# A change to a kernel

A Trainium2 kernel in raw Bass. Each change is traced through the code before it is run; then its result is given, and at the end why.

## The inputs

From the reference program:

~~~python
D_MODEL = 1024
BATCH = 1
SEQ = 512
DEPTH = 1
DEC_BATCH = 1
DEC_SEQ = 64
PAST_LEN = 256
CHUNK = 64
HEAD_DIM = 64
A_HEADS = 8
A_KV_HEADS = 2
A_GROUP = A_HEADS // A_KV_HEADS
WINDOW = 128
WIN_CHUNKS = WINDOW // CHUNK
B_HEADS = 8
FOX_BLOCK = 128
ROPE_THETA = 10000.0
ATTN_SCALE = HEAD_DIM ** -0.5
A_Q = A_HEADS * HEAD_DIM
A_KV = A_KV_HEADS * HEAD_DIM
B_W = B_HEADS * HEAD_DIM
IN_COLS = A_Q + 2 * A_KV + 3 * B_W + B_HEADS + 2 * D_MODEL
PEER_HEADS = 8
N_SUBKEYS = 128
N_EXPERTS = N_SUBKEYS * N_SUBKEYS
PEER_TOPK = 16
PEER_KEY_DIM = 256
PEER_HALF = PEER_KEY_DIM // 2
PEER_BLOCK = 128
RMS_EPS = 1e-6
FGATE_BIAS_INIT = 3.0
kernel_name = 'hybrid_swa_fox_peer_stream_step'
_drawn_inputs = setup_inputs
def setup_inputs(seed: int = 0) -> dict:
    key = jax.random.key(seed)
    ks = jax.random.split(key, 20)
    f32 = jnp.float32
    def nrm(k, shape, scale):
        return jax.random.normal(k, shape, f32) * scale
    swa_rows = min(WINDOW, PAST_LEN)
    return {
        'x_prompt': nrm(ks[0], (BATCH, SEQ, D_MODEL), 1.0),
        'x_sample': nrm(ks[1], (DEC_BATCH, DEC_SEQ, D_MODEL), 1.0),
        'cache_swa_k': nrm(ks[2], (DEPTH, DEC_BATCH, swa_rows, A_KV_HEADS, HEAD_DIM), 1.0),
        'cache_swa_v': nrm(ks[3], (DEPTH, DEC_BATCH, swa_rows, A_KV_HEADS, HEAD_DIM), 1.0),
        'cache_fox_k': nrm(ks[4], (DEPTH, DEC_BATCH, PAST_LEN, B_HEADS, HEAD_DIM), 1.0),
        'cache_fox_v': nrm(ks[5], (DEPTH, DEC_BATCH, PAST_LEN, B_HEADS, HEAD_DIM), 1.0),
        'cache_fox_logf': jax.nn.log_sigmoid(FGATE_BIAS_INIT + nrm(ks[6], (DEPTH, DEC_BATCH, PAST_LEN, B_HEADS), 0.5)),
        'g_mix': 1.0 + nrm(ks[7], (DEPTH, D_MODEL), 0.02),
        'w_in': nrm(ks[8], (DEPTH, D_MODEL, IN_COLS), D_MODEL ** -0.5),
        'b_fgate': FGATE_BIAS_INIT + nrm(ks[9], (DEPTH, B_HEADS), 0.1),
        'sinks': nrm(ks[10], (DEPTH, A_HEADS), 0.5),
        'w_a_out': nrm(ks[11], (DEPTH, A_Q, D_MODEL), A_Q ** -0.5),
        'w_b_out': nrm(ks[12], (DEPTH, B_W, D_MODEL), B_W ** -0.5),
        'w_out': nrm(ks[13], (DEPTH, D_MODEL, D_MODEL), D_MODEL ** -0.5),
        'g_ffn': 1.0 + nrm(ks[14], (DEPTH, D_MODEL), 0.02),
        'w_pq': nrm(ks[15], (DEPTH, D_MODEL, PEER_HEADS * PEER_KEY_DIM), D_MODEL ** -0.5),
        'peer_sub_keys': nrm(ks[16], (DEPTH, PEER_HEADS, 2, N_SUBKEYS, PEER_HALF), PEER_HALF ** -0.5),
        'peer_u': nrm(ks[17], (DEPTH, N_EXPERTS, D_MODEL), D_MODEL ** -0.5),
        'peer_v': nrm(ks[18], (DEPTH, N_EXPERTS, D_MODEL), 0.2),
        'g_final': 1.0 + nrm(ks[19], (D_MODEL,), 0.02),
    }
def setup_inputs(seed=0):
    import zlib
    import numpy as np
    out = dict(_drawn_inputs(seed))
    spreads = {}
    factors = {'cache_fox_logf': 44.352, 'g_mix': 2.846, 'sinks': 64.0, 'g_ffn': 11.28, 'g_final': 7.998}
    for name, (base, spread) in spreads.items():
        noise = np.random.default_rng([zlib.crc32(name.encode()), seed]).standard_normal(out[name].shape)
        drawn = base * np.exp(spread * noise) if base else spread * noise
        out[name] = __import__('jax').numpy.asarray(drawn.astype(out[name].dtype))
    for name, factor in factors.items():
        out[name] = (out[name] * factor).astype(out[name].dtype)
    return out
~~~

## The kernel

This version passes the check below. Parts that the changes do not touch are left out, as marked.

~~~python
from contextlib import ExitStack
import numpy as np
import concourse.bass as bass
from concourse import mybir
ALU = mybir.AluOpType
ACT = mybir.ActivationFunctionType
AX_X = mybir.AxisListType.X
F32 = mybir.dt.float32
U32 = mybir.dt.uint32
P = 128
D = 1024
KC = D // P
SEQ, DEC, PAST = 512, 64, 256
HD = 64
HEADS = 8
KV = 2
GRP = HEADS // KV
WINDOW = 128
SCALE = HD ** -0.5
EPS = 1e-6
MASKED = -1e30
REPLACED = -3e38
TILES = 5
ROWS = [P, P, P, P, DEC]
PART = {"A": (0, 1), "B": (2, 3, 4)}
TOKENS = {"A": 256, "B": 320}
TOPK = 16
NSUB = 128
GROUP = TOPK
RING = 8
DIAGS = 4
GROUPS_A = 2 * HEADS
GROUPS = GROUPS_A + 2 * HEADS + HEADS // 2
UNROLLED = 22
PROJ = [("qa", 0), ("qa", 1), ("kv", 0), ("qb", 0), ("qb", 1), ("kb", 0), ("kb", 1), ("vb", 0), ("vb", 1)]
PC = 256
STAGED = ("qa", "kv", "qb", "kb")
VECTOR_SLOTS = (3, 7, 11, 15)
STAGES = 4
BANKS = 4
TRI = 896
C_IDENT, C_CAUSAL, C_FOLD, C_COS, C_SIN, C_IOTA, C_END = 0, 128, 256, 512, 672, 832, 848
def part_of(t):
    return "A" if t in PART["A"] else "B"
def column_of(t):
    return P * (t - PART[part_of(t)][0])
def group_place(g):
    if g < GROUPS_A:
        return g % 2, g // 2
    n = g - GROUPS_A
    return (2 + n // HEADS, n % HEADS) if n < 2 * HEADS else (4, 2 * (n - 2 * HEADS))
def slots_of_pe(g):
    return [j for j in range(GROUP) if g >= GROUPS_A or j not in VECTOR_SLOTS]
def pe_before(g):
    n = len(VECTOR_SLOTS)
    if isinstance(g, int) and g < GROUPS_A:
        return g * (GROUP - n)
    return g * GROUP - GROUPS_A * n
def branches(part):
    return [(t, br) for t in PART[part] for br in ("swa", "fox")]
def units(part):
    return [(t, br, h) for t, br in branches(part) for h in range(HEADS)]
def branch_number(t, br):
    return 2 * t + (br == "fox")
def unit_number(t, br, h):
    return branch_number(t, br) * HEADS + h
def attention_items(part):
    n = len(units(part))
    out = []
    for v in range(n + 2):
        out.append((("att", part, v), 1.0))
        if v >= 9 and (v - 9) % 8 == 0:
            out.append((("ytr",) + branches(part)[(v - 9) // 8], 1.0))
    return out
def merge_items(part):
    n = TOKENS[part]
    us = n * 4 / 2400
    out = [(("gate", part, m, w), us * (KC if w < 2 else KC // 2)) for m in range(KC) for w in range(4)]
    for q in range(4):
        for t in PART[part]:
            out.append((("wout", part, q, t), KC * 256 * 4 / 2400))
            if q == 3:
                out.append((("norm", 5 + t), 2.0))
    return out
def project_items(part):
    out, waiting = [], None
    for n, (c, half) in enumerate(PROJ):
        for t in PART[part]:
            out.append((("proj", n, t), KC * PC * 4 / 2400))
            if waiting:
                out.append((("tr",) + waiting, 0.5))
            last = half == 1 or c == "kv"
            waiting = (c, t) if last and c in STAGED else None
    return out
def select_items(g):
    return [("score", g), ("halves", g), ("sums", g), ("places", g), ("weights", g)]
def plan():
    before = [("norm", 0), ("norm", 1)]
    inserted = {4: [("norm", 2)], 8: [("norm", 3)], 11: [("norm", 4)], 14: [("forget", t) for t in range(TILES)],
                17: [("logf",)]}
    for n, (item, _) in enumerate(project_items("A")):
        before.append(item)
        before += inserted.get(n, [])
    before.append(("cumulate",))
    before += [i for i, _ in attention_items("A")]
    before += [i for i, _ in merge_items("A")]
    before += [("query", "A", 0, 0), ("query", "A", 0, 1)]
    before += select_items(0)
    rest = project_items("B") + attention_items("B") + merge_items("B")
    for h in range(HEADS):
        rest += [(("query", "B", h, p), KC * TOKENS["B"] * 4 / 2400) for p in range(2)]
        for g in (GROUPS_A + h, GROUPS_A + HEADS + h):
            rest += [(i, 0.4) for i in select_items(g)]
        if h % 2 == 0:
            rest.append((("even", h // 2), 0.4))
        else:
            rest += [(i, 0.4) for i in select_items(GROUPS_A + 2 * HEADS + h // 2)]
    slots = {}
    budget = 0.0
    for s in range(UNROLLED):
        front = []
        if s % 2 == 0 and s // 2 + 1 < HEADS:
            front = [(("query", "A", s // 2 + 1, p), KC * TOKENS["A"] * 4 / 2400) for p in range(2)]
        for j in range(2, GROUP):
            here = slots.setdefault((s, j), [])
            if 3 <= j < 13 and j % 2 and s + 1 < GROUPS_A:
                here.append(select_items(s + 1)[(j - 3) // 2])
            if s in (18, 19) and j == 4:
                here.append(("norm", 10 + s - 18))
            budget = min(budget + (1.75 if s <= GROUPS_A else 1.26), 3.0)
            while budget > 0 and (front or rest):
                if not front and rest[0][0][0] == "score" and (s, j) <= (GROUPS_A - 2, 11):
                    break
                item, cost = (front or rest).pop(0)
                here.append(item)
                budget -= cost
    slots.setdefault((UNROLLED - 1, GROUP - 1), []).extend(i for i, _ in rest)
    return before, slots
def jobs_of(item):
    kind = item[0]
    if kind == "norm" and item[1] < 10:
        return [("nt", item[1], 0), ("nt", item[1], 1)]
    if kind in ("proj", "forget", "tr", "gate", "wout", "query", "even", "score"):
        return [item]
    if kind == "cumulate":
        return [("cumulate", 0), ("cumulate", 1)]
    if kind == "ytr":
        return [item]
    if kind == "att":
        _, part, v = item
        us = units(part)
        out = []
        if v < len(us):
            out.append(("scores",) + us[v])
        if 0 <= v - 1 < len(us):
            out.append(("pt",) + us[v - 1])
        if 0 <= v - 2 < len(us):
            out.append(("values",) + us[v - 2])
        return out
    return []
def weight_piece(item):
    if item[0] == "gate":
        return ("gates", item[1], item[2]) if item[3] < 2 else ("branches", item[1], item[2])
    if item[0] == "wout":
        return ("wout", item[1], item[2])
    if item[0] == "query":
        return ("query", item[1], item[2])
    if item[0] == "proj":
        return ("proj", part_of(item[2]), item[1])
    return None
def layer(nc, x_prompt, x_sample, w_proj, w_forget, w_gates, w_branches, w_out, w_pq, sub_keys,
          g_mix, g_ffn, g_final, b_fgate, sinks, swa_kT, swa_k, swa_v, fox_kT, fox_v, fox_logf, consts, tri_d,
          peer_u, peer_v, y_prompt, y_sample, p_swa_k, p_swa_v, p_fox_k, p_fox_v, p_logf,
          s_swa_k, s_swa_v, s_fox_k, s_fox_v, s_logf):
    before, slots = plan()
    order = list(before)
    for s in range(UNROLLED):
        for j in range(GROUP):
            order += slots.get((s, j), [])
    finals = [("norm", 10 + t) for t in PART["B"]]
    jobs = {}
    for item in order:
        for job in jobs_of(item):
            jobs[job] = len(jobs)
    pieces, last_job = {}, {}
    for item in order:
        w = weight_piece(item)
        if w:
            pieces.setdefault(w, len(pieces))
            last_job[w] = jobs_of(item)[-1]
    selects = [i[1] for i in order if i[0] == "score"]
    select_number = {g: n for n, g in enumerate(selects)}
    plain = [g for g in selects if group_place(g)[0] != 4]
    paired = [g for g in selects if group_place(g)[0] == 4]
    staged = [(c, t) for part in "AB" for c in STAGED for t in PART[part]]
    staged_number = {key: n for n, key in enumerate(staged)}
    ropes = [i for i in order if i[0] == "proj" and PROJ[i[1]][0] in ("qa", "kv")]
    rope_number = {i: n for n, i in enumerate(ropes)}
    with ExitStack() as ctx:
        def sb(name, shape, dt=F32):
            return ctx.enter_context(nc.sbuf_tensor(name, shape, dt))
        def sem(name):
            return ctx.enter_context(nc.semaphore(name))
        qx = sb("qx", [P, 5120])
        qT = {"A": qx[:, 0:2048].rearrange("p (b n) -> p b n", b=8),
              "B": qx[:, 2048:4608].rearrange("p (b n) -> p b n", b=8)}
        x_part = {"A": qx[:, 0:2048].rearrange("p (t d) -> p t d", d=D),
                  "B": qx[:, 2048:5120].rearrange("p (t d) -> p t d", d=D)}
        hT = {"A": sb("hT_A", [P, KC, 256]), "B": sb("hT_B", [P, KC, 320])}
        kk = sb("kk", [P, 4032])
        kaT = kk[:, 0:512]
# ... lines 212 to 214 left out
        h2 = {"A": sb("h2_A", [P, 2, D]), "B": kk[:, 0:3072].rearrange("p (t d) -> p t d", d=D)}
# ... lines 216 to 218 left out
        cache_vb = sb("cache_vb", [P, 2, HEADS * HD])
        shared = sb("shared", [P, KC * 384])
        mixed = shared[:].rearrange("p (k n) -> p k n", k=KC)
        stage = shared[:, 0:STAGES * 512].rearrange("p (t d) -> p t d", d=512)
        rope_c, rope_s = shared[:, 2048:2048 + PC], shared[:, 2560:2560 + PC]
        u_ring = sb("u_ring", [P, RING, D])
        v_ring = sb("v_ring", [P, RING, D])
# ... lines 226 to 244 left out
        gates = sb("gates", [P, GROUPS * GROUP])
# ... lines 246 to 282 left out
        bank = [ctx.enter_context(nc.psum_tensor(f"bank{i}", [P, 512], F32)) for i in range(BANKS)]
        summed = [[ctx.enter_context(nc.psum_tensor(f"summed{a}{b}", [P, 512], F32)) for b in range(2)]
# ... lines 285 to 322 left out
        def bank_of(job):
            return bank[jobs[job] % BANKS]
        def full(eng, job):
            n = jobs[job]
            eng.wait_ge(bank_full[n % BANKS], n // BANKS + 1)
        def used(eng, job):
            n = jobs[job]
            eng.wait_ge(bank_used[n % BANKS], n // BANKS + 1)
        def release(job):
            return bank_used[jobs[job] % BANKS]
        def piece_ap(w):
            return w_ring[:, pieces[w] % 2, :]
        def x_of(t):
            return x_part[part_of(t)][:, t - PART[part_of(t)][0], :]
        def h2_of(t):
            return h2[part_of(t)][:, t - PART[part_of(t)][0], :]
        def key_span(t, br):
            if br == "swa":
                if t == 4:
                    return kaT_s, 0, [(P, cache_va[:, :]), (DEC, va[0:DEC, 4, :])]
                first = max(t - 1, 0)
                return kaT, P * first, [(P, va[:, i, :]) for i in range(first, t + 1)]
            if t == 4:
                return kbT_s, 0, [(P, cache_vb[:, 0, :]), (P, cache_vb[:, 1, :]), (DEC, vb[0:DEC, 4, :])]
            return kbT, 0, [(P, vb[:, i, :]) for i in range(t + 1)]
        def group_x(g, offset=None):
            return x_part["B"][:, offset, :] if offset is not None else x_of(group_place(g)[0])
        def group_h(g, offset=None):
            return h2["B"][:, offset, :] if offset is not None else h2_of(group_place(g)[0])
        def stage_stores(c, t):
            return int(c == "kb" or (c == "kv" and t >= 3))
        def stores_of_stage(b, upto=None):
            keys = [k for k, n in staged_number.items() if n % STAGES == b and (upto is None or n < upto)]
            return 16 * sum(stage_stores(*k) for k in keys)
        block = ctx.enter_context(nc.Block())
        @block.sync
        def _(sp):
            def load_x_tmp(t):
                if t >= 2:
                    sp.wait_ge(normed, t - 1)
                src = x_prompt[P * t:P * t + P, :] if t < 4 else x_sample
                sp.dma_start(x_tmp[0:ROWS[t], t % 2, :], src).then_inc(x_tmp_loaded[t % 2], 16)
            by_number = sorted(pieces, key=pieces.get)
            def load_piece(n):
                kind, part, i = by_number[n]
                if n >= 2:
                    full(sp, last_job[by_number[n - 2]])
                src = {"proj": w_proj, "gates": w_gates, "branches": w_branches, "wout": w_out, "query": w_pq}[kind][i]
                sp.dma_start(w_ring[:, n % 2, 0:src.shape[1]], src).then_inc(w_loaded[n % 2], 16)
            load_x_tmp(0)
            sp.dma_start(g_row[:], g_mix.partition_broadcast(P)).then_inc(g_loaded, 16)
            sp.dma_start(const[:], consts).then_inc(const_loaded, 16)
            load_x_tmp(1)
            load_piece(0)
            load_piece(1)
            load_x_tmp(2)
            load_piece(2)
            load_x_tmp(3)
            load_piece(3)
            load_x_tmp(4)
            sp.dma_start(w_f, w_forget).then_inc(cache_loaded, 16)
            for dst, src in ((bias_f[:], b_fgate.partition_broadcast(P)), (sink[:], sinks.partition_broadcast(P)),
                             (tri, tri_d), (cache_f[:], fox_logf), (kaT_s[:, 0:WINDOW], swa_kT),
                             (kbT_s[:, :, 0:PAST], fox_kT), (cache_va[:], swa_v), (cache_vb[:], fox_v)):
                sp.dma_start(dst, src).then_inc(cache_loaded, 16)
            for dst, src in ((s_swa_k, swa_k), (s_swa_v, swa_v)):
                sp.dma_start(dst[0:WINDOW - DEC, :], src[DEC:WINDOW, :]).then_inc(outputs_stored, 16)
            for n, w in enumerate(by_number):
                kind, part, i = w
                if n < 4:
                    continue
                load_piece(n)
                if n == len(PROJ):
                    sp.dma_start(keysT[:], sub_keys).then_inc(keys_loaded, 16)
                    sp.wait_ge(normed, 5)
                    sp.dma_start(g_row[:], g_ffn.partition_broadcast(P)).then_inc(g_loaded, 16)
                former, part = by_number[n - 1][0:2]
                if former == "branches" and by_number[n - 1][2] == KC - 1:
                    full(sp, ("gate", part, KC - 1, 3))
                    for t in PART[part]:
                        if t < 4:
                            sp.dma_start(x_of(t), x_prompt[P * t:P * t + P, :]).then_inc(x_loaded, 16)
                        else:
                            for half in range(2):
                                sp.dma_start(x_of(t)[DEC * half:DEC * half + DEC, :], x_sample).then_inc(x_loaded, 16)
                if w == ("query", "B", 0):
                    sp.wait_ge(normed, 10)
                    sp.dma_start(g_row[:], g_final.partition_broadcast(P)).then_inc(g_loaded, 16)
            for t in range(TILES):
                sp.wait_ge(normed, 11 + t)
                dst = y_prompt[P * t:P * t + P, :] if t < 4 else y_sample
                sp.dma_start(dst, h2_of(t)[0:ROWS[t], :]).then_inc(y_stored, 16)
            sp.wait_ge(y_stored, 16 * TILES)
        @block.gpsimd
        def _(pool):
            def copy_indices(g, dst, number, looped=False):
                nc.gpsimd.tensor_copy(dst, experts[:, bass.ds(g * GROUP, GROUP)]).then_inc(idx_copied, 1)
                pool.wait_ge(idx_copied, number)
                if looped:
                    pool.sem_inc(paced, 1)
            def gather(table, ring, landed, idx, j, looped):
                if looped:
                    pool.sem_inc(paced, 1)
                nc.gpsimd.indirect_dma_start(
                    ring[:, j % RING, :], None, table,
                    bass.IndirectOffsetOnAxis(idx[:, j:j + 1], 0)).then_inc(landed[j % RING], 16)
            def gather_u(g, par, j, looped=False):
                pool.wait_ge(u_free, g * GROUP + (j + 1))
                gather(peer_u, u_ring, u_landed, idx_u[:, par, :], j, looped)
            def gather_v(g, par, j, looped=False):
                if looped:
                    pool.wait_ge(v_free, pe_before(g) + (j + 1 - RING))
                elif g * GROUP + j >= RING:
                    g0, j0 = divmod(g * GROUP + j - RING, GROUP)
                    if j0 in slots_of_pe(g0):
                        pool.wait_ge(v_free, pe_before(g0) + slots_of_pe(g0).index(j0) + 1)
                    else:
                        pool.wait_ge(v_taken, len(VECTOR_SLOTS) * g0 + VECTOR_SLOTS.index(j0) + 1)
                gather(peer_v, v_ring, v_landed, idx_v[:, par, :], j, looped)
            for g in range(UNROLLED):
                pool.wait_ge(selected, select_number[g] + 1)
                copy_indices(g, idx_u[:, g % 2, :], max(2 * g, 1))
# ... lines 445 to 450 left out
            pool.wait_ge(selected, GROUPS)
            with pool.Fori(0, (GROUPS - UNROLLED) // 2) as p:
                for par in range(2):
                    g = p * 2 + (UNROLLED + par)
                    copy_indices(g, idx_u[:, par, :], g * 2, True)
                    copy_indices(g - 1, idx_v[:, 1 - par, :], g * 2 + 1, True)
# ... lines 457 to 464 left out
        def _(pe):
            def take_bank(job):
                n = jobs[job]
                if n >= BANKS:
                    pe.wait_ge(bank_used[n % BANKS], n // BANKS)
                return bank_of(job)
            def done(ins, job):
                ins.then_inc(bank_full[jobs[job] % BANKS], 1)
            def front(item):
# ... lines 474 to 490 left out
                elif kind == "proj":
# ... lines 492 to 495 left out
                    for k in range(KC):
                        mm = nc.tensor.matmul(ps[0:ROWS[t], 0:PC],
                                              hT[part_of(t)][:, k, column_of(t):column_of(t) + ROWS[t]],
                                              wv[:, k, :], start=(k == 0), stop=(k == KC - 1))
                    done(mm, item)
                elif kind == "forget":
# ... lines 502 to 505 left out
                    ps = take_bank(item)
                    for k in range(KC):
                        mm = nc.tensor.matmul(ps[0:ROWS[t], 0:HEADS],
                                              hT[part_of(t)][:, k, column_of(t):column_of(t) + ROWS[t]],
                                              w_f[:, k, :], start=(k == 0), stop=(k == KC - 1))
                    done(mm, item)
                elif kind == "tr":
                    _, c, t = item
                    for n, (name, _half) in enumerate(PROJ):
                        if name == c and c in ("qa", "kv"):
                            pe.wait_ge(roped, rope_number[("proj", n, t)] + 1)
                        elif name == c:
                            used(pe, ("proj", n, t))
                    ps = take_bank(item)
                    src = stage[:, staged_number[(c, t)] % STAGES, :]
                    for b in range(1 if c == "kv" else 4):
                        mm = nc.tensor.transpose(ps[:, P * b:P * b + ROWS[t]], src[0:ROWS[t], P * b:P * b + P],
                                                 ident[0:ROWS[t], 0:ROWS[t]])
                    done(mm, item)
                elif kind == "cumulate":
                    pe.wait_ge(logf_step, 5)
                    ps = take_bank(("cumulate", 0))
                    for i in range(4):
                        mm = nc.tensor.matmul(ps[0:HEADS, 0:SEQ], logf[:, i, :], tri[:, 384 - P * i:384 - P * i + SEQ],
                                              start=(i == 0), stop=(i == 3))
                    done(mm, ("cumulate", 0))
                    ps = take_bank(("cumulate", 1))
                    n = PAST + DEC
                    for i in range(3):
                        r = P if i < 2 else DEC
                        src = cache_f[:, i, :] if i < 2 else logf[0:DEC, 4, :]
                        mm = nc.tensor.matmul(ps[0:HEADS, 0:n], src, tri[0:r, 384 - P * i:384 - P * i + n],
                                              start=(i == 0), stop=(i == 2))
                    done(mm, ("cumulate", 1))
                elif kind == "att":
                    attention(item)
                elif kind == "ytr":
                    _, t, br = item
                    pe.wait_ge(y_ready, branch_number(t, br) + 1)
                    ps = take_bank(item)
                    for b in range(4):
                        mm = nc.tensor.transpose(ps[:, P * b:P * b + ROWS[t]], y_rows[0:ROWS[t], P * b:P * b + P],
                                                 ident[0:ROWS[t], 0:ROWS[t]])
                    done(mm, item)
                elif kind == "gate":
                    _, part, m, w4 = item
                    n = TOKENS[part]
                    if m == 0 and w4 == 0:
                        for t, br in branches(part):
                            used(pe, ("ytr", t, br))
                    ps = take_bank(item)
                    piece = piece_ap(w)
                    if w4 < 2:
                        wv = piece.rearrange("p (w k n) -> p w k n", w=2, k=KC)
                        for k in range(KC):
                            mm = nc.tensor.matmul(ps[:, 0:n], wv[:, w4, k, :], hT[part][:, k, :],
                                                  start=(k == 0), stop=(k == KC - 1))
                    else:
                        wv = piece[:, 0:1024].rearrange("p (w k n) -> p w k n", w=2, k=4)
                        for k in range(4):
                            mm = nc.tensor.matmul(ps[:, 0:n], wv[:, w4 - 2, k, :], qT[part][:, 4 * (w4 - 2) + k, :],
                                                  start=(k == 0), stop=(k == 3))
                    done(mm, item)
                elif kind == "wout":
                    _, part, q, t = item
                    pe.wait_ge(mixed_ready, KC if part == "A" else 3 * KC)
                    ps = take_bank(item)
                    wv = piece_ap(w).rearrange("p (k n) -> p k n", k=KC)
                    for k in range(KC):
                        mm = nc.tensor.matmul(ps[:, 0:256], mixed[:, k, column_of(t):column_of(t) + P], wv[:, k, :],
                                              start=(k == 0), stop=(k == KC - 1))
                    done(mm, item)
                elif kind == "query":
                    _, part, h, p2 = item
                    n = TOKENS[part]
                    if h == 0 and p2 == 0:
                        for t in PART[part]:
                            used(pe, ("nt", 5 + t, 1))
                    ps = take_bank(item)
                    wv = piece_ap(w).rearrange("p (k n) -> p k n", k=KC)
                    for k in range(KC):
                        mm = nc.tensor.matmul(ps[:, 0:n], wv[:, k, P * p2:P * p2 + P], hT[part][:, k, :],
                                              start=(k == 0), stop=(k == KC - 1))
                    done(mm, item)
                elif kind == "even":
                    h = 2 * item[1]
                    used(pe, ("query", "B", h, 1))
                    ps = take_bank(item)
                    for p2 in range(2):
                        mm = nc.tensor.matmul(ps[0:DEC, P * p2:P * p2 + P], q_even[:, p2, :], keysT[:, 2 * h + p2, :],
                                              start=True, stop=True)
                    done(mm, item)
                elif kind == "score":
                    t, h = group_place(item[1])
                    h += t == 4
                    if item[1] == 0:
                        pe.wait_ge(keys_loaded, 16)
                    used(pe, ("query", part_of(t), h, 1))
                    ps = take_bank(item)
                    for p2 in range(2):
                        q = q_odd[:, p2, :] if t == 4 else qp[:, h % 2, p2, column_of(t):column_of(t) + P]
                        mm = nc.tensor.matmul(ps[:, P * p2:P * p2 + P], q, keysT[:, 2 * h + p2, :],
                                              start=True, stop=True)
                    done(mm, item)
            def attention(item):
                _, part, v = item
                us = units(part)
                if v < len(us):
                    t, br, h = us[v]
                    r, c = ROWS[t], column_of(t)
                    kT, first, blocks = key_span(t, br)
                    n = sum(b[0] for b in blocks)
                    if v == 0:
                        for pt in PART[part]:
                            for cc in STAGED:
                                used(pe, ("tr", cc, pt))
                            for piece in (7, 8):
                                used(pe, ("proj", piece, pt))
                        used(pe, ("cumulate", 1))
                    job = ("scores", t, br, h)
# ... lines 626 to 690 left out
        def _(act):
            def copy_out(job, dst, src, scale=1.0):
                nc.scalar.activation(dst, src, ACT.Copy, scale=scale).then_inc(release(job), 1)
            def front(item):
                kind = item[0]
                if kind == "norm":
# ... lines 697 to 704 left out
                    else:
                        if n < 10:
                            used(act, ("wout", part_of(t), 3, t))
                        else:
                            last = [g for g in range(GROUPS) if group_place(g)[0] == t][-1]
                            act.wait_ge(collected, 2 + last + 1)
                            act.wait_ge(v_taken, len(VECTOR_SLOTS) * GROUPS_A)
                        src, dst = x_of(t), h2_of(t)
                    nc.scalar.activation(dst, src, ACT.Square, accum_out=stat[0:r, 0, n:n + 1]).then_inc(
# ... lines 714 to 808 left out
                elif kind == "gate" and item[3] < 2:
# ... lines 810 to 812 left out
                    if m > 0:
                        used(act, ("gate", part, m - 1, w4 + 2))
                    nc.scalar.activation(gate_sig[:, w4, 0:n], bank_of(item)[:, 0:n], ACT.Sigmoid).then_inc(
                        release(item), 1)
                elif kind == "query":
# ... lines 818 to 843 left out
            def gelu(g, par):
                act.wait_ge(u_free, g * GROUP + (RING + GROUP))
                nc.scalar.activation(gelu_sb[:, par, :], dots_sb[:, par, :], ACT.Gelu).then_inc(gelu_ready, 1)
            def diagonal(g, par, n, fold_of):
                if n == 0:
                    act.wait_ge(weights_ready, g + 1)
                if not isinstance(g, int) or pe_before(g) + n >= DIAGS:
                    act.wait_ge(v_free, pe_before(g) + (n + 1 - DIAGS))
                if not isinstance(g, int):
                    act.sem_inc(paced_scalar, 1)
                j = slots_of_pe(g)[n] if isinstance(g, int) else n
                nc.scalar.activation(diag[:, n % DIAGS, :], fold[:, fold_of, :], ACT.Copy,
                                     scale=weights_sb[:, par, j:j + 1]).then_inc(diag_ready, 1)
# ... lines 857 to 884 left out
        def _(dve):
            chain = [0]
            def step(ins):
                chain[0] += 1
                ins.then_inc(vector_chain, 1)
                return chain[0]
            def behind(n):
                dve.wait_ge(vector_chain, n)
            def front(item):
                kind = item[0]
                if kind == "norm":
# ... lines 896 to 918 left out
                elif kind == "logf":
# ... lines 920 to 923 left out
                    behind(step(nc.vector.tensor_tensor(z3, raw_f[:], bias_f[:].unsqueeze(1).broadcast_to(
                        [P, TILES, HEADS]), ALU.add)))
                    nc.vector.scalar_tensor_tensor(na, z, -1.0, z, ALU.mult, ALU.min).then_inc(logf_step, 1)
                    dve.wait_ge(logf_step, 2)
                    nc.vector.tensor_scalar(u, e, 1.0, None, ALU.add).then_inc(logf_step, 1)
# ... lines 929 to 935 left out
                    nc.vector.scalar_tensor_tensor(logf[:].rearrange("p t h -> p (t h)"), z, 0.0, ln,
                                                   ALU.min, ALU.subtract).then_inc(logf_step, 1)
                    behind(step(nc.vector.tensor_scalar(neg_sink[:], sink[:], -1.0, None, ALU.mult)))
                elif kind == "cumulate":
# ... lines 940 to 958 left out
                elif kind == "gate" and item[3] >= 2:
# ... lines 960 to 971 left out
                    nc.vector.tensor_tensor(gate_tmp[:, w4 - 2, 0:n], bank_of(item)[:, 0:n],
                                            gate_sig[:, w4 - 2, 0:n], ALU.mult).then_inc(release(item), 1)
                    if w4 == 3:
                        used(dve, item)
# ... lines 976 to 988 left out
            def project(item):
# ... lines 990 to 1003 left out
                if c in ("qb", "kb"):
                    nc.vector.tensor_copy(dst[:, PC * half:PC * half + PC], ps[0:r, 0:PC]).then_inc(release(item), 1)
                    return
                heads = GRP if c == "qa" else KV
# ... lines 1008 to 1012 left out
                def table(a):
                    return a[0:r, t, :].unsqueeze(1).broadcast_to([r, 2 * heads, HD // 2])
                def halves(a):
                    return a[0:r, 0:w].rearrange("p (a b) -> p a b", b=HD // 2)
# ... lines 1017 to 1027 left out
            def attention(item):
                _, part, v = item
                us = units(part)
                if v < len(us):
# ... lines 1032 to 1039 left out
                    if br == "swa":
# ... lines 1041 to 1045 left out
                        behind(step(nc.vector.tensor_reduce(dst, ps[0:r, 0:n], AX_X, ALU.max, negate=True)))
                        nc.vector.tensor_tensor(dst, dst, neg_sink[0:r, h:h + 1], ALU.min).then_inc(rowmax_ready, 1)
                    else:
                        last = ps[0:r, n - r:n]
# ... lines 1050 to 1061 left out
            def select(part, g):
# ... lines 1063 to 1113 left out
                else:
                    dve.wait_ge(exp_ready, select_number[g] + 1)
                    behind(step(nc.vector.reciprocal(small[:, 2:3], small[:, 1:2])))
                    nc.vector.tensor_scalar(gates[:, cols], best_e[:], small[:, 2:3], None, ALU.mult).then_inc(
                        selected, 1)
            def dot(g, par, j, h_rows):
                dve.wait_ge(u_landed[j % RING], g * (2 * 16) + 16 * (j // RING + 1))
                u = u_ring[:, j % RING, :]
                nc.vector.scalar_tensor_tensor(u, u, 1.0, h_rows, ALU.mult, ALU.mult,
                                               accum_out=dots_sb[:, par, j:j + 1]).then_inc(u_free, 1)
            def weigh(g, par):
                dve.wait_ge(gelu_ready, g + 1)
                nc.vector.tensor_tensor(weights_sb[:, par, :], gelu_sb[:, par, :],
                                        gates[:, bass.ds(g * GROUP, GROUP)], ALU.mult).then_inc(weights_ready, 1)
            def collect(g, par, rows):
                dve.wait_ge(v_free, pe_before(g + 1))
                dve.wait_ge(collected, g + 2)
                if isinstance(g, int) and g <= GROUPS_A:
                    early = len([j for j in VECTOR_SLOTS if j < 8]) if g + 1 < GROUPS_A else 0
                    dve.wait_ge(v_taken, len(VECTOR_SLOTS) * min(g + 1, GROUPS_A) + early)
                for c in range(2):
                    o = rows[:, 512 * c:512 * c + 512]
                    ins = nc.vector.tensor_tensor(o, o, summed[par][c][:], ALU.add)
                ins.then_inc(collected, 1)
            def add_rows(g, j, rows):
                n = len(VECTOR_SLOTS) * g + VECTOR_SLOTS.index(j)
                dve.wait_ge(weights_ready, g + 1)
                dve.wait_ge(v_landed[j % RING], g * (2 * 16) + 16 * (j // RING + 1))
                dve.wait_ge(collected, 2 + (g - 1 if j <= 8 and g else g))
                if n:
                    dve.wait_ge(v_taken, n)
                nc.vector.scalar_tensor_tensor(rows, v_ring[:, j % RING, :], weights_sb[:, g % 2, j:j + 1], rows,
                                               ALU.mult, ALU.add).then_inc(v_taken, 1)
# ... lines 1147 to 1151 left out
            dve.wait_ge(const_loaded, 16)
            for item in before:
                front(item)
            for s in range(UNROLLED):
                for j in range(GROUP):
                    dot(s, s % 2, j, group_h(s))
                    if j == 0 and s >= 1:
                        weigh(s - 1, (s - 1) % 2)
                    if j in VECTOR_SLOTS and 1 <= s <= GROUPS_A:
                        add_rows(s - 1, j, group_x(s - 1))
                    if j == 8 and s >= 2:
                        collect(s - 2, s % 2, group_x(s - 2))
                    for item in slots.get((s, j), ()):
                        front(item)
            with dve.Fori(0, (GROUPS - UNROLLED) // 2) as p:
                for par in range(2):
                    first = UNROLLED - GROUPS_A + par
                    for j in range(GROUP):
                        dot(p * 2 + (UNROLLED + par), par, j, group_h(None, (p * 2 + first) // HEADS))
                        if j == 0:
                            weigh(p * 2 + (UNROLLED + par - 1), 1 - par)
                        if j == 8:
                            collect(p * 2 + (UNROLLED + par - 2), par, group_x(None, (p * 2 + (first - 2)) // HEADS))
            weigh(GROUPS - 1, 1)
            collect(GROUPS - 2, 0, group_x(GROUPS - 2))
            collect(GROUPS - 1, 1, group_x(GROUPS - 1))
            for item in finals:
                front(item)
def constants():
    c = np.zeros((P, C_END), np.float32)
    c[:, C_IDENT:C_IDENT + P] = np.eye(P)
    row, col = np.arange(P)[:, None], np.arange(P)[None, :]
    c[:, C_CAUSAL:C_CAUSAL + P] = np.where(col <= row, 0.0, MASKED)
    c[:, C_FOLD:C_FOLD + P] = np.eye(P)
    c[:, C_FOLD + P:C_FOLD + 2 * P] = (row % DEC == col)
    half = HD // 2
    inv = (np.float32(10000.0) ** (-np.arange(half, dtype=np.float32) / np.float32(half))).astype(np.float32)
    for t in range(TILES):
        pos = (np.arange(P) + (P * t if t < 4 else PAST)).astype(np.float32)
        angle = (pos[:, None] * inv[None, :]).astype(np.float32)
        c[:, C_COS + half * t:C_COS + half * t + half] = np.cos(angle)
        c[:, C_SIN + half * t:C_SIN + half * t + half] = np.sin(angle)
    c[:, C_IOTA:C_IOTA + TOPK] = np.arange(TOPK)
    tri = (np.arange(TRI)[None, :] >= np.arange(P)[:, None] + 384).astype(np.float32)
    return c, tri
def kernel(x_prompt, x_sample, cache_swa_k, cache_swa_v, cache_fox_k, cache_fox_v, cache_fox_logf, g_mix, w_in,
           b_fgate, sinks, w_a_out, w_b_out, w_out, g_ffn, w_pq, peer_sub_keys, peer_u, peer_v, g_final):
    import concourse.bacc as bacc
    from concourse.bass_utils import run_bass_kernel_spmd
    def rows_in(w, k=KC):
        return np.asarray(w).reshape(k, P, -1).transpose(1, 0, 2)
    w = rows_in(w_in[0])
    c, d, e = 2304, 2312, 3336
    ga, gb = w[:, :, d:e], w[:, :, e:]
    wa, wb = rows_in(w_a_out[0], 4), rows_in(w_b_out[0], 4)
    def cut(arrays, n):
        s = np.stack(arrays, 1)
        s = s.reshape(P, s.shape[1], s.shape[2], -1, n).transpose(3, 0, 1, 2, 4)
        return s.reshape(s.shape[0], P, -1)
    const, tri = constants()
    arrays = {
        "x_prompt": np.asarray(x_prompt)[0], "x_sample": np.asarray(x_sample)[0],
        "w_proj": cut([w[:, :, 0:c]], PC), "w_forget": w[:, :, c:d],
        "w_gates": cut([ga, gb], P), "w_branches": cut([wa, wb], P),
        "w_out": cut([rows_in(w_out[0])], 256), "w_pq": cut([rows_in(w_pq[0])], 256),
        "sub_keys": np.asarray(peer_sub_keys)[0].transpose(3, 0, 1, 2).reshape(P, 2 * HEADS, NSUB),
        "g_mix": np.asarray(g_mix)[0], "g_ffn": np.asarray(g_ffn)[0], "g_final": np.asarray(g_final),
        "b_fgate": np.asarray(b_fgate)[0], "sinks": np.asarray(sinks)[0],
        "swa_kT": np.asarray(cache_swa_k)[0, 0].reshape(WINDOW, P).T,
        "swa_k": np.asarray(cache_swa_k)[0, 0].reshape(WINDOW, P),
        "swa_v": np.asarray(cache_swa_v)[0, 0].reshape(WINDOW, P),
        "fox_kT": np.asarray(cache_fox_k)[0, 0].reshape(PAST, 4, P).transpose(2, 1, 0),
        "fox_v": np.asarray(cache_fox_v)[0, 0].reshape(2, P, 512).transpose(1, 0, 2),
        "fox_logf": np.asarray(cache_fox_logf)[0, 0].reshape(2, P, HEADS).transpose(1, 0, 2),
        "consts": const, "tri": tri, "peer_u": np.asarray(peer_u)[0], "peer_v": np.asarray(peer_v)[0],
    }
    arrays = {f"in_{k}": np.ascontiguousarray(v) for k, v in arrays.items()}
    outs = [(SEQ, D), (DEC, D), (WINDOW, P), (WINDOW, P), (SEQ, 512), (SEQ, 512), (SEQ, HEADS),
            (WINDOW, P), (WINDOW, P), (DEC, 512), (DEC, 512), (DEC, HEADS)]
    nc = bacc.Bacc("TRN2", target_bir_lowering=False, num_devices=1, dynamic_dma_scratch_size=8192)
    args = [nc.dram_tensor(k, v.shape, mybir.dt.from_np(v.dtype), kind="ExternalInput").ap()
            for k, v in arrays.items()]
    args += [nc.dram_tensor(f"out_{i}", s, F32, kind="ExternalOutput").ap() for i, s in enumerate(outs)]
    layer(nc, *args)
    r = run_bass_kernel_spmd(nc, [arrays], core_ids=[0]).results[0]
    shapes = [(1, SEQ, D), (1, DEC, D), (1, 1, WINDOW, KV, HD), (1, 1, WINDOW, KV, HD), (1, 1, SEQ, HEADS, HD),
              (1, 1, SEQ, HEADS, HD), (1, 1, SEQ, HEADS), (1, 1, WINDOW, KV, HD), (1, 1, WINDOW, KV, HD),
              (1, 1, DEC, HEADS, HD), (1, 1, DEC, HEADS, HD), (1, 1, DEC, HEADS)]
    return tuple(r[f"out_{i}"].reshape(s) for i, s in enumerate(shapes))
~~~

## The check

Each version is built for the chip and then run in the instruction-level simulator with its race detector on. The run must end, and the outputs must be finite and agree with the reference within bounds. A version can fail by a data race, a semaphore race, a deadlock, NaN or inf, wrong values, a read of memory that it has not written, or a refusal by the build. The simulator fills memory that was never written with NaN and refuses most reads of bytes that still belong to an earlier tile.

## Change 1, to the kernel above

~~~diff
--- before.py
+++ after.py
@@ -31,7 +31,9 @@
 DIAGS = 4
 GROUPS_A = 2 * HEADS
 GROUPS = GROUPS_A + 2 * HEADS + HEADS // 2
-UNROLLED = 22
+UNROLLED = 24
+RATE_A, RATE_B = 1.75, 1.26
+ATTENTION_COST, SELECT_COST = 1.0, 0.75
 PROJ = [("qa", 0), ("qa", 1), ("kv", 0), ("qb", 0), ("qb", 1), ("kb", 0), ("kb", 1), ("vb", 0), ("vb", 1)]
 PC = 256
 STAGED = ("qa", "kv", "qb", "kb")
@@ -75,7 +77,7 @@
 def merge_items(part):
     n = TOKENS[part]
     us = n * 4 / 2400
-    out = [(("gate", part, m, w), us * (KC if w < 2 else KC // 2)) for m in range(KC) for w in range(4)]
+    out = [(("gate", part, m, w), us * (KC if w < 2 else KC // 2)) for m in range(KC) for w in (0, 2, 1, 3)]
     for q in range(4):
         for t in PART[part]:
             out.append((("wout", part, q, t), KC * 256 * 4 / 2400))
@@ -105,16 +107,16 @@
     before += [i for i, _ in attention_items("A")]
     before += [i for i, _ in merge_items("A")]
     before += [("query", "A", 0, 0), ("query", "A", 0, 1)]
-    before += select_items(0)
-    rest = project_items("B") + attention_items("B") + merge_items("B")
+    before += select_items(0) + select_items(1)
+    rest = project_items("B") + [(i, ATTENTION_COST) for i, _ in attention_items("B")] + merge_items("B")
     for h in range(HEADS):
         rest += [(("query", "B", h, p), KC * TOKENS["B"] * 4 / 2400) for p in range(2)]
         for g in (GROUPS_A + h, GROUPS_A + HEADS + h):
-            rest += [(i, 0.4) for i in select_items(g)]
+            rest += [(i, SELECT_COST) for i in select_items(g)]
         if h % 2 == 0:
             rest.append((("even", h // 2), 0.4))
         else:
-            rest += [(i, 0.4) for i in select_items(GROUPS_A + 2 * HEADS + h // 2)]
+            rest += [(i, SELECT_COST) for i in select_items(GROUPS_A + 2 * HEADS + h // 2)]
     slots = {}
     budget = 0.0
     for s in range(UNROLLED):
@@ -123,13 +125,13 @@
             front = [(("query", "A", s // 2 + 1, p), KC * TOKENS["A"] * 4 / 2400) for p in range(2)]
         for j in range(2, GROUP):
             here = slots.setdefault((s, j), [])
-            if 3 <= j < 13 and j % 2 and s + 1 < GROUPS_A:
-                here.append(select_items(s + 1)[(j - 3) // 2])
+            if 5 <= j < 15 and j % 2 and s + 2 < GROUPS_A:
+                here.append(select_items(s + 2)[(j - 5) // 2])
             if s in (18, 19) and j == 4:
                 here.append(("norm", 10 + s - 18))
-            budget = min(budget + (1.75 if s <= GROUPS_A else 1.26), 3.0)
+            budget = min(budget + (RATE_A if s <= GROUPS_A else RATE_B), 3.0)
             while budget > 0 and (front or rest):
-                if not front and rest[0][0][0] == "score" and (s, j) <= (GROUPS_A - 2, 11):
+                if not front and rest[0][0][0] == "score" and (s, j) <= (GROUPS_A - 3, 13):
                     break
                 item, cost = (front or rest).pop(0)
                 here.append(item)
@@ -160,7 +162,7 @@
     return []
 def weight_piece(item):
     if item[0] == "gate":
-        return ("gates", item[1], item[2]) if item[3] < 2 else ("branches", item[1], item[2])
+        return ("merge", item[1], 2 * item[2] + item[3] % 2)
     if item[0] == "wout":
         return ("wout", item[1], item[2])
     if item[0] == "query":
@@ -168,7 +170,7 @@
     if item[0] == "proj":
         return ("proj", part_of(item[2]), item[1])
     return None
-def layer(nc, x_prompt, x_sample, w_proj, w_forget, w_gates, w_branches, w_out, w_pq, sub_keys,
+def layer(nc, x_prompt, x_sample, w_proj, w_forget, w_merge, w_out, w_pq, sub_keys,
           g_mix, g_ffn, g_final, b_fgate, sinks, swa_kT, swa_k, swa_v, fox_kT, fox_v, fox_logf, consts, tri_d,
           peer_u, peer_v, y_prompt, y_sample, p_swa_k, p_swa_v, p_fox_k, p_fox_v, p_logf,
           s_swa_k, s_swa_v, s_fox_k, s_fox_v, s_logf):
@@ -367,7 +369,7 @@
                 kind, part, i = by_number[n]
                 if n >= 2:
                     full(sp, last_job[by_number[n - 2]])
-                src = {"proj": w_proj, "gates": w_gates, "branches": w_branches, "wout": w_out, "query": w_pq}[kind][i]
+                src = {"proj": w_proj, "merge": w_merge, "wout": w_out, "query": w_pq}[kind][i]
                 sp.dma_start(w_ring[:, n % 2, 0:src.shape[1]], src).then_inc(w_loaded[n % 2], 16)
             load_x_tmp(0)
             sp.dma_start(g_row[:], g_mix.partition_broadcast(P)).then_inc(g_loaded, 16)
@@ -397,7 +399,7 @@
                     sp.wait_ge(normed, 5)
                     sp.dma_start(g_row[:], g_ffn.partition_broadcast(P)).then_inc(g_loaded, 16)
                 former, part = by_number[n - 1][0:2]
-                if former == "branches" and by_number[n - 1][2] == KC - 1:
+                if former == "merge" and by_number[n - 1][2] == 2 * KC - 1:
                     full(sp, ("gate", part, KC - 1, 3))
                     for t in PART[part]:
                         if t < 4:
@@ -556,14 +558,14 @@
                     ps = take_bank(item)
                     piece = piece_ap(w)
                     if w4 < 2:
-                        wv = piece.rearrange("p (w k n) -> p w k n", w=2, k=KC)
+                        wv = piece[:, 0:KC * P].rearrange("p (k n) -> p k n", k=KC)
                         for k in range(KC):
-                            mm = nc.tensor.matmul(ps[:, 0:n], wv[:, w4, k, :], hT[part][:, k, :],
+                            mm = nc.tensor.matmul(ps[:, 0:n], wv[:, k, :], hT[part][:, k, :],
                                                   start=(k == 0), stop=(k == KC - 1))
                     else:
-                        wv = piece[:, 0:1024].rearrange("p (w k n) -> p w k n", w=2, k=4)
+                        wv = piece[:, KC * P:(KC + 4) * P].rearrange("p (k n) -> p k n", k=4)
                         for k in range(4):
-                            mm = nc.tensor.matmul(ps[:, 0:n], wv[:, w4 - 2, k, :], qT[part][:, 4 * (w4 - 2) + k, :],
+                            mm = nc.tensor.matmul(ps[:, 0:n], wv[:, k, :], qT[part][:, 4 * (w4 - 2) + k, :],
                                                   start=(k == 0), stop=(k == 3))
                     done(mm, item)
                 elif kind == "wout":
@@ -1202,18 +1204,17 @@
         return np.asarray(w).reshape(k, P, -1).transpose(1, 0, 2)
     w = rows_in(w_in[0])
     c, d, e = 2304, 2312, 3336
-    ga, gb = w[:, :, d:e], w[:, :, e:]
-    wa, wb = rows_in(w_a_out[0], 4), rows_in(w_b_out[0], 4)
-    def cut(arrays, n):
-        s = np.stack(arrays, 1)
-        s = s.reshape(P, s.shape[1], s.shape[2], -1, n).transpose(3, 0, 1, 2, 4)
+    def cut(array, n):
+        s = array.reshape(P, array.shape[1], -1, n).transpose(2, 0, 1, 3)
         return s.reshape(s.shape[0], P, -1)
+    merge = [np.concatenate([cut(gate, P), cut(rows_in(out[0], 4), P)], 2)
+             for gate, out in ((w[:, :, d:e], w_a_out), (w[:, :, e:], w_b_out))]
     const, tri = constants()
     arrays = {
         "x_prompt": np.asarray(x_prompt)[0], "x_sample": np.asarray(x_sample)[0],
-        "w_proj": cut([w[:, :, 0:c]], PC), "w_forget": w[:, :, c:d],
-        "w_gates": cut([ga, gb], P), "w_branches": cut([wa, wb], P),
-        "w_out": cut([rows_in(w_out[0])], 256), "w_pq": cut([rows_in(w_pq[0])], 256),
+        "w_proj": cut(w[:, :, 0:c], PC), "w_forget": w[:, :, c:d],
+        "w_merge": np.stack(merge, 1).reshape(2 * KC, P, -1),
+        "w_out": cut(rows_in(w_out[0]), 256), "w_pq": cut(rows_in(w_pq[0]), 256),
         "sub_keys": np.asarray(peer_sub_keys)[0].transpose(3, 0, 1, 2).reshape(P, 2 * HEADS, NSUB),
         "g_mix": np.asarray(g_mix)[0], "g_ffn": np.asarray(g_ffn)[0], "g_final": np.asarray(g_final),
         "b_fgate": np.asarray(b_fgate)[0], "sinks": np.asarray(sinks)[0],
~~~

### Trace

1. Hunks in order.
- Constants: `UNROLLED` 22 to 24; named rates and costs. Touches unrolled ranges, `Fori` trip counts, `idx_copied` counts.
- `merge_items`: gate order (0, 2, 1, 3); touches job-to-bank mapping, `gate_sig`, `gate_tmp`, `mixed`.
- `plan`: groups 0 and 1 selected in `before`; slot s selects group s+2 at j = 5..13; select cost 0.75; break at (13, 13). Touches `qp`, `experts`, `gates`, `selected`.
- `weight_piece`: key `("merge", part, 2*m + w%2)`.
- `layer` signature: `w_merge` replaces two arguments.
- `load_piece` source table; x-load trigger on piece 15; `w_ring`, `w_loaded`, `x_loaded`.
- TensorE gate: new slices of the piece.
- Host: new `cut`, `merge`, `w_merge`.

2. Host layout. `cut(gate, 128)` on [128, 8, 1024] gives [8, 128, 1024], piece m ordered (k, n). `cut(rows_in(out[0], 4), 128)` gives [8, 128, 512]. Concatenated: [8, 128, 1536]. `np.stack(merge, 1)` is [8, 2, 128, 1536], reshaped to [16, 128, 1536], index 2m + branch. `w%2` maps w = 0, 2 to branch a and w = 1, 3 to branch b, which matches. Gate columns 0:1024, branch columns 1024:1536; 1536 fits the 2048 columns that proj pieces occupy. For the other weights the single-array `cut` equals the old one. The dict order matches the new signature.

3. Weight ring. Are both users of a piece done before it is overwritten? Piece 2m serves (m,0),(m,2); piece 2m+1 serves (m,1),(m,3). `last_job` becomes (m,2) and (m,3). `load_piece(n)` runs `full(sp, last_job[by_number[n - 2]])`; matmuls complete in program order, so (m,0) has also finished reading. Pieces remain contiguous in `order`: A proj 0-8, merge 9-24, wout 25-28. Query pieces inserted through `front` can split a piece's items, as (m,0), query, query, (m,2): piece n+2 then waits for (m,2), which needs only piece n. No cycle arises. The trigger `by_number[n - 1][2] == 2 * KC - 1` fires once per part and waits on `("gate", part, 7, 3)`, still the last reader of `qT`, whose bytes `x_part` reuses.

4. Gate order on ScalarE and VectorE. Jobs run (m,0),(m,2),(m,1),(m,3) on four consecutive banks. ScalarE writes `gate_sig[:, w4]` after `used(act, ("gate", part, m - 1, w4 + 2))`, an earlier job in either order. VectorE at (m,2) reads `gate_sig[:, 0]` from (m,0), at (m,3) `gate_sig[:, 1]` from (m,1); both producers precede. TensorE's `take_bank` for (m+1,0) waits on the release of (m,0). The VectorE waits for the gate are left out.

5. Fori counts. (36 − 24)//2 = 6 trips. `first` = 8 + par: `group_h` offset (2p + 8 + par)//8 is 1 for g = 24..31 (tile 3) and 2 for g = 32..35 (tile 4), agreeing with `group_place`. Collect for g = 22 uses offset 6//8 = 0, tile 2; for g = 24, offset 1. Copy numbers: unrolled g = 23 uses 46, the loop starts at 48 and 49. `pe_before(24)` = 384 − 64 = 320 under the loop formula. The counts agree.

6. Is each group selected before its gather? GpSimd waits `selected >= select_number[g] + 1` before copying indices for g, and VectorE's `dot(g, 0)` waits for that gather, so the select of g must sit in a slot before g. Part A: group s+2 in slot s, up to group 15 in slot 13. Part B depends on the budget. Costs in `rest`: projections 27 × 3.413 + 11 × 0.5 = 97.7; attention 26 + 6 items = 32; merge 8 × 12.8 = 102.4, wout 12 × 3.413 = 41, norms 6. Total 279. Front queries: 14 × 3.413 = 47.8. Supply is 14 × 1.75 = 24.5 per slot. Then two B queries (8.53): score of group 16 pops once 335.3 is spent, step 335.3/1.75 ≈ 192, about (13, 11). The break holds it to (13, 14), after `weights` of group 15 at (13, 13); the budget caps at 3.

7. Remaining B selects. Cost per even head: 8.53 + 7.5 + 0.4 = 16.4; odd head: 8.53 + 11.25 = 19.8. Counting from (13, 14) with 3.0 in hand, supply reaches about 4.75 by the end of slot 13, 29.25 (14), 53.75 (15), 78.25 (16), then 17.64 per slot: 95.9 (17), 113.5 (18), 131.2 (19), 148.8 (20). Demand until a select ends: g16 3.75, g17 20.2, g18 40.0, g19 56.4, g20 76.2, g21 92.6, g22 112.4, g23 128.8, all 136.3. So g16 ends by slot 14, g19 in 16, g20 in 16, g21 in 17, g22 in 18, g23 in 19, everything in slot 20. Each lands before its own slot, and `selected` reaches 36 before the loop.

8. Final norms at (18, 4) and (19, 4) wait `collected >= 2 + last + 1` for groups 14 and 15, collected at slots 16 and 17. `g_final` loads after piece `("query", "B", 0)`, in slot 13. Closed by position.

9. `qp` lifetime for part A. The buffer is `qp[:, h % 2, p2, ...]`. `before` now holds query h=0, scores of g0 and g1 (both h=0). Slot 0: query h=1 pops at j=2 (budget 1.75 → −1.66) and j=3 (0.09 > 0), score g2 (h=1) follows at (0, 5), g3 at (1, 5). Slot 2: query h=2 overwrites half 0, last read by g1 in `before`; score g4 at (2, 5). With carried budget the worst case starts near −4.27: p=0 pops by j=4 leaving about −2.4, p=1 needs two steps, j=6. Would score precede query p=1? `here.append(select…)` comes before the pops at j=5.

10. The carried budget has to be run. Slot 0-1 items cost 3.413 (or 0.5). After t steps supply is 1.75t; an item pops at step t when spending so far is below 1.75t. Slot 2 begins at t = 29 (50.75); score g4 is appended at t = 32 before pops, so p=1 must pop by t = 31 (54.25). Spending before slot 2 is the first cumulative sum ≥ 49: 2 queries 6.83, six proj 27.31, then `tr` items enter: n=1 t=2 already counted among six; recount: proj(0,·)×3, proj(1,2), proj(1,3)+tr, proj(1,4)+tr gives 6.83 + 20.48 + 1.0 = 28.31; proj(2,2)+tr 32.22; (2,3)+tr 36.13; (2,4)+tr 40.05; (3,2)+tr 43.96; (3,3) 47.37; (3,4) 50.79. p=0 pops at t = 30 (52.5), sum 54.20 < 54.25, p=1 pops at t = 31. Just in time.

11. In general p=1 pops by j=4 only if the budget leaving the odd slot exceeds 3.413 − 5.25 = −1.84. Slot 4: threshold 98. From 57.61: (4,2) 61.03, (4,3)+tr 64.94, (4,4)+tr 68.85, (5,2)+tr 72.77, 76.18, 79.59, (6,2) 83.01, (6,3)+tr 86.92, (6,4)+tr 90.83, (7,2)+tr 94.75, (7,3) 98.16. Budget −0.16: fine. Slot 6, threshold 147: after queries 104.99, four proj 118.64, unit-cost attention passes 147 at 147.64: fine.

12. Slot 8, threshold 196: 154.47, three attention items 157.47, then gates alternate 4.267, 2.133: six pairs give 195.87 < 196, so one more 4.267 pops, 200.13. Budget −4.13. j=2: −2.38; j=3: −0.63; j=4: 1.12, query (A,5,0) pops, −2.30; j=5: `("score", 10)` is appended, budget −0.55; query (A,5,1) pops at j=6.

13. Group 10 is (t=0, h=5). TensorE's score runs `used(pe, ("query", part_of(t), h, 1))`, waiting for the release of job `("query","A",5,1)`. That job stands later in TensorE's own stream, and its bank is released only after its matmuls. The wait cannot be met. The 195.87 margin is 0.13; the cap of 3.0 never binds earlier, as the budget stays below it with these costs.

14. Weighing: layout, ring and loop counts close. Step 13 is certain on every schedule: TensorE waits on a job it has not issued, and the other engines stall behind it. The forecast is a deadlock in slot 8.

Verdict before the run: it deadlocks (chance of passing: 7 in 100).

### Result

The version deadlocked.

~~~text
DeadlockException: Deadlock detected!
simulate(): machine quiescent with 15 timeline(s) still parked — deadlock:
  Core 0: PE waits for ACT, ACT waits for PE.
  The program has branches, so an instruction said to be still to come may never run.
  Core 0: PE is stuck at I-6561 (EventSemaphore, just before kernel.py:609): bank_used3 (Sem107) is 100 and must be >= 101. ACT I-9466 (Activation, kernel.py:6
~~~

## Trying a fix

Step 13 found it. The printed PE line fits: `("score", 10)` is job 402 and `("query", "A", 5, 1)` job 403, so `used` needs `bank_used3` at 101 and finds 100. ACT's line is cut. A repair must put pending `front` queries before the score.

~~~diff
--- before.py
+++ after.py
@@ -127,4 +127,8 @@
             here = slots.setdefault((s, j), [])
             if 5 <= j < 15 and j % 2 and s + 2 < GROUPS_A:
+                while front:
+                    item, cost = front.pop(0)
+                    here.append(item)
+                    budget -= cost
                 here.append(select_items(s + 2)[(j - 5) // 2])
             if s in (18, 19) and j == 4:
~~~

Emptying `front` before each select item puts both queries of a head ahead of its score at every even slot, whatever the budget. The costs are still charged. Part B attention has 50 items, not 26; recounted with that, group 16 is selected in slot 14, group 23 in slot 21, and all groups by slot 21, still in time. The left-out waits for `qp` and the select buffers remain the risk; a pass is likely. Chance of passing: 86 in 100.

The patched version passed the check.

The run confirms that emptying `front` before a select item removes the deadlock; it was not run on a chip. The patch cures the fault: in slot 8 it places the delayed query ahead of the score and still charges its cost. It gives up the budget's hold on queries still in `front` at that point. Placing both queries where `front` is filled would be another place to mend.

## Why change 1 failed

The rule comes from the code: an engine's wait must not name a job that stands later in that engine's own stream. In the original kernel slot s scored group s+1, so the queries of head s//2+1 had the whole even slot before their first score; the change left them only j = 2 to 4. A chip would hang too (not run).

The trace in hindsight. Step 13 decided it, with the right pair, but on miscounted costs.
- Step 6: "11 × 0.5 = 97.7" is 12 transposes, 98.16; "26 + 6 items" is 50 + 6 = 56; "Total 279" is 303.5; group 16's score pops near (14, 11), so the break does not hold it.
- Step 7: the count from "(13, 14) with 3.0 in hand" starts too early, for the same reason; "everything in slot 20" is slot 21, and "g20 in 16, g21 in 17, g22 in 18, g23 in 19" are slots 18, 18, 20 and 21; each select still precedes its own slot.
- Step 8: "in slot 13" is slot 14.
- Step 12: "three attention items", "200.13" and "−4.13" are 27 items, 198.53 and −2.53; "six pairs give 195.87" is two pairs and 194.27; the queries pop at j=3 and j=5, not "j=4" and "j=6". At j=5 the score is still appended first.
- Step 13: "The 195.87 margin is 0.13" comes from the same miscount; the sum before the last gate item is 194.27, which leaves 1.73.

Step 4's "four consecutive banks" and its wait of (m+1,0) on (m,0) do not hold throughout part B: in slot 8 the two queries and the score stand between gate jobs (1,0) and (1,2). `take_bank` waits for the job four numbers earlier, whichever that is.

Step 4 left VectorE's gate waits unchecked, as those lines are left out; the patched version keeps the new gate order and passed.

To carry over. When a change moves a consumer earlier in a plan whose producers are placed by a running cost budget, run the budget at every slot with recounted item totals and confirm that each job waited on stands earlier in the same engine's stream.
